# A change to a kernel

A Trainium2 kernel in raw Bass. Each change is traced through the code before it is run; then its result is given, and at the end why.

## The inputs

From the reference program:

~~~python
D_MODEL = 1024
BATCH = 1
SEQ = 512
DEPTH = 2
N_MIXERS = 2
N_MLA_LAYERS = (DEPTH + 1) // 2
N_HGRN_LAYERS = DEPTH // 2
N_NORMS_PER_LAYER = 6
D_FF = 2816
MLA_HEADS = 8
QK_NOPE_DIM = 128
QK_ROPE_DIM = 64
V_HEAD_DIM = 128
Q_LORA_RANK = 256
KV_LORA_RANK = 128
ROPE_THETA = 10000.0
Q_BLOCK = 128
HGRN_HEADS = 8
HGRN_F_DIM = D_MODEL // HGRN_HEADS
HGRN_I_DIM = D_MODEL // HGRN_HEADS
CHUNK = 64
EPS = 1e-6
MAX_POS_OFFSET = 4096
kernel_name = "hybrid_mla_hgrn2_macaron_encoder"
_drawn_inputs = setup_inputs
def setup_inputs(seed: int = 0) -> dict:
    key = jax.random.key(seed)
    ks = jax.random.split(key, 15)
    def w(k, shape, fan_in):
        return jax.random.normal(k, shape, jnp.float32) * fan_in ** -0.5
    def gain(k, shape):
        return 1.0 + 0.05 * jax.random.normal(k, shape, jnp.float32)
    x = jax.random.normal(ks[0], (BATCH, SEQ, D_MODEL), jnp.float32)
    positions = (jnp.arange(SEQ, dtype=jnp.int32)[None, :]
                 + jax.random.randint(ks[1], (BATCH, 1), 0, MAX_POS_OFFSET, dtype=jnp.int32))
    norm_gains = gain(ks[2], (DEPTH, N_NORMS_PER_LAYER, D_MODEL))
    ffn_w_in = w(ks[3], (DEPTH, 2, D_MODEL, 2 * D_FF), D_MODEL)
    ffn_w_out = w(ks[4], (DEPTH, 2, D_FF, D_MODEL), D_FF)
    mla_w_in = w(ks[5], (N_MLA_LAYERS, D_MODEL, Q_LORA_RANK + KV_LORA_RANK + QK_ROPE_DIM), D_MODEL)
    mla_q_norm = gain(ks[6], (N_MLA_LAYERS, Q_LORA_RANK))
    mla_kv_norm = gain(ks[7], (N_MLA_LAYERS, KV_LORA_RANK))
    mla_w_uq = w(ks[8], (N_MLA_LAYERS, Q_LORA_RANK, MLA_HEADS * (QK_NOPE_DIM + QK_ROPE_DIM)), Q_LORA_RANK)
    mla_w_ukv = w(ks[9], (N_MLA_LAYERS, KV_LORA_RANK, MLA_HEADS * (QK_NOPE_DIM + V_HEAD_DIM)), KV_LORA_RANK)
    mla_w_o = w(ks[10], (N_MLA_LAYERS, MLA_HEADS * V_HEAD_DIM, D_MODEL), MLA_HEADS * V_HEAD_DIM)
    hgrn_w_in = w(ks[11], (N_HGRN_LAYERS, D_MODEL, 5 * D_MODEL), D_MODEL)
    hgrn_lower_bound = 0.1 * jax.random.normal(ks[12], (2, DEPTH, HGRN_HEADS * HGRN_F_DIM), jnp.float32)
    hgrn_out_norm = gain(ks[13], (N_HGRN_LAYERS, D_MODEL))
    hgrn_w_o = w(ks[14], (N_HGRN_LAYERS, D_MODEL, D_MODEL), D_MODEL)
    return {"x": x, "positions": positions, "norm_gains": norm_gains,
            "ffn_w_in": ffn_w_in, "ffn_w_out": ffn_w_out,
            "mla_w_in": mla_w_in, "mla_q_norm": mla_q_norm, "mla_kv_norm": mla_kv_norm,
            "mla_w_uq": mla_w_uq, "mla_w_ukv": mla_w_ukv, "mla_w_o": mla_w_o,
            "hgrn_w_in": hgrn_w_in, "hgrn_lower_bound": hgrn_lower_bound,
            "hgrn_out_norm": hgrn_out_norm, "hgrn_w_o": hgrn_w_o}
def setup_inputs(seed=0):
    import zlib
    import numpy as np
    out = dict(_drawn_inputs(seed))
    spreads = {}
    factors = {'hgrn_lower_bound': 8.0}
    for name, (base, spread) in spreads.items():
        noise = np.random.default_rng([zlib.crc32(name.encode()), seed]).standard_normal(out[name].shape)
        drawn = base * np.exp(spread * noise) if base else spread * noise
        out[name] = __import__('jax').numpy.asarray(drawn.astype(out[name].dtype))
    for name, factor in factors.items():
        out[name] = (out[name] * factor).astype(out[name].dtype)
    return out
~~~

## The kernel

This version passes the check below. Parts that the changes do not touch are left out, as marked.

~~~python
from contextlib import ExitStack, contextmanager
import numpy as np
import concourse.bass as bass
from concourse import mybir
F32 = mybir.dt.float32
F32R = mybir.dt.float32r
I32 = mybir.dt.int32
U32 = mybir.dt.uint32
ACT = mybir.ActivationFunctionType
ALU = mybir.AluOpType
AX = mybir.AxisListType.X
P = 128
D_MODEL, SEQ, DEPTH, D_FF = 1024, 512, 2, 2816
HEADS = 8
HALF = HEADS // 2
KB = D_MODEL // P
FB = D_FF // P
TB = SEQ // P
Q_RANK, KV_RANK, ROPE = 256, 128, 64
# ... lines 20 to 40 left out
MADE_TILES = 2
# ... lines 42 to 57 left out
def unit_order():
    order = [("turn", 0, 0), ("turn", 0, 1)]
    for n in range(QUARTERS):
        order += [("64", n, 0), ("128", n, 0), ("256", n, 0), ("256", n, 1), ("keys", n, 0), ("keys", n, 1),
                  ("state", n, 0), ("state", n, 1)]
        if n + 1 < QUARTERS:
            order.append(("turn", n + 1, 0))
        order += [("o", n, 0), ("o", n, 1)]
        if n + 1 < QUARTERS:
            order.append(("turn", n + 1, 1))
    return {unit: n + 1 for n, unit in enumerate(order)}
# ... lines 69 to 78 stand in the diff
HGRN_TILES = QUARTERS * QUARTER_TILES + KB
HGRN_OUT = QUARTERS * QUARTER_TILES
LATE = (HGRN_OUT + RING, HGRN_OUT + RING + 1, HGRN_OUT + RING + 2)
TILES_OF = {"ffn": FFN_TILES, "mla": MLA_TILES, "hgrn": HGRN_TILES}
SUBLAYERS = [("ffn", 0, 0, 1), ("mla", 0, 2, 3), ("ffn", 1, 4, 5),
             ("ffn", 2, 6, 7), ("hgrn", 0, 8, 9), ("ffn", 3, 10, 11)]
PAIRS_FIRST = (ENTRY + EXTRA) // 2
UP_LOOPS = (UP_TILES - ENTRY - EXTRA) // RING
def tile_slots():
    slots, ring = [], 0
    for kind, _, _, _ in SUBLAYERS:
        for t in range(TILES_OF[kind]):
            if ENTRY <= t < ENTRY + EXTRA:
                slots.append(RING + t - ENTRY)
            elif kind == "hgrn" and t in LATE:
                slots.append(RING + EXTRA + t - LATE[0])
            else:
                slots.append(ring % RING)
# ... lines 97 to 109 left out
GROUPS_OF = {"ffn": UP_TILES + KB, "mla": len(MLA_BANKS), "hgrn": HGRN_TILES}
# ... lines 111 to 116 left out
        self.base, self.more = 0, start
# ... lines 118 to 120 left out
    def next(self, n=1):
        self.more += n
        return self.count
class Stream:
    def __init__(self):
        self.tile = 0
    def slot(self):
        self.tile += 1
        return TILE_SLOT[self.tile - 1]
@contextmanager
def loop(engine, times, *rates, stream=None):
    before = [(count.base, count.more) for count, _ in rates]
    first = stream.tile if stream else 0
    with engine.Fori(0, times) as i:
        for (count, per), (base, more) in zip(rates, before):
# ... lines 136 to 139 left out
    for (count, per), (base, more) in zip(rates, before):
        count.base, count.more = base, more + times * per
    if stream:
        assert (stream.tile - first) % RING == 0
        stream.tile = first + times * (stream.tile - first)
def build(nc, x, w_up, w_down, w_mla, w_turned, w_hgrn, columns, consts, positions, out):
    ctx = ExitStack()
    with ctx:
        def sb(name, shape, dt=F32):
            return ctx.enter_context(nc.sbuf_tensor(name, shape, dt))
        def sem(name):
            return ctx.enter_context(nc.semaphore(name))
# ... lines 152 to 156 left out
        xt = sb("xt", [P, KB, SEQ])
        xg_hi = sb("xg_hi", [P, KB, SEQ], F32R)
# ... lines 159 to 168 left out
        root = sb("root", [P, 4 * TB])
        recip = sb("recip", [P, 4 * TB])
        rr_pre = sb("rr_pre", [P, TB])
        t_a = sb("t_a", [P, SEQ])
# ... lines 173 to 226 left out
        def tile_slot(n, at):
            return (nc.alloc_sbuf_tensor_at(f"raw{n}", [P, TILE], F32, offset=at),
                    nc.alloc_sbuf_tensor_at(f"w_lo{n}", [P, TILE], F32R, offset=at),
                    nc.alloc_sbuf_tensor_at(f"w_hi{n}", [P, TILE], F32R, offset=at + 4 * TILE))
        slots = [tile_slot(n, ring_at + n * 8 * TILE) for n in range(RING)]
        slots += [tile_slot(RING + n, arena_at + arena_bytes - (EXTRA - n) * 8 * TILE) for n in range(EXTRA)]
        slots += [tile_slot(RING + EXTRA + n, arena_at + n * 8 * TILE) for n in range(len(LATE))]
        MADE = len(slots)
        slots += [tile_slot(MADE + n, made_at + n * 8 * TILE) for n in range(MADE_TILES)]
        raw, w_lo, w_hi = zip(*slots)
        psum = ctx.enter_context(nc.psum_tensor("psum", [P, 8, SEQ], F32))
        STAT, WIDE = 2, 3
# ... lines 239 to 244 left out
        MASKED_BANK, FIFTH_BANK, UNIT_BANKS = 6, 6, (7, 2)
        TAIL_BANKS = 3, UNIT_BANKS[UNITS % 2]
        cols_in = sem("cols_in")
        const_in = sem("const_in")
        turned_in = sem("turned_in")
        block_made = sem("block_made")
        block_out = sem("block_out")
        made_hi = sem("made_hi")
        made_ready = sem("made_ready")
        pos_in = sem("pos_in")
        x_in = [sem(f"x_in{j}") for j in range(KB)]
        stored = sem("stored")
        raw_full = [sem(f"raw_full{n}") for n in range(RING + EXTRA + len(LATE))]
        hi_made = sem("hi_made")
        w_ready = sem("w_ready")
        lo_made = sem("lo_made")
        w_free = sem("w_free")
        group_done = sem("group_done")
        drained = sem("drained")
        sq_ready = sem("sq_ready")
        sq_added = sem("sq_added")
        pre_sq = sem("pre_sq")
        pre_summed = sem("pre_summed")
        lora_sq = sem("lora_sq")
        stat_done = sem("stat_done")
        root_done = sem("root_done")
# ... lines 271 to 274 left out
        chunk_hi = sem("chunk_hi")
        chunk_ready = sem("chunk_ready")
# ... lines 277 to 284 left out
        zeros_made = sem("zeros_made")
# ... lines 286 to 350 left out
        def _(sp):
            stream = Stream()
            tile = Count()
            def load(src, blocks=8, after=None):
                if after is not None:
                    sp.wait_ge(w_free, after)
                slot = stream.slot()
                tile.more += 1
                sp.dma_start(raw[slot][:, 0:blocks * P], src).then_inc(raw_full[slot], 16)
            def load_ring(src, blocks=8):
                load(src, blocks, tile.count - (RING - 1))
            def load_next(src):
                load(src, 8, tiles_freed_for(stream.tile))
            def load_entry(srcs):
                begin = tile.count
                for n, src in enumerate(srcs):
                    if n < ENTRY:
                        load_next(src)
# ... lines 369 to 378 stand in the diff
            sp.dma_start(pos, positions.to_broadcast([P, SEQ])).then_inc(pos_in, 16)
            for s, (kind, n, _, _) in enumerate(SUBLAYERS):
                if kind == "ffn":
                    if s:
                        load_entry([w_up[n, t] for t in range(ENTRY + EXTRA)])
                    for t in range(ENTRY + EXTRA, ENTRY + EXTRA + RING):
                        load_next(w_up[n, t])
                    with loop(sp, UP_LOOPS - 1, (tile, RING), stream=stream) as i:
                        for j in range(RING):
                            load_ring(w_up[n, i * RING + (ENTRY + EXTRA + RING + j)])
                    for t in range(ENTRY + EXTRA + UP_LOOPS * RING, UP_TILES):
                        load_ring(w_up[n, t])
                    with loop(sp, KB // 4, (tile, 4 * len(DOWN_PARTS)), stream=stream) as i:
# ... lines 392 to 396 left out
                elif kind == "mla":
                    load_entry([w_mla[t] for t in range(ENTRY + EXTRA)])
                    for t in range(ENTRY + EXTRA, MLA_TILES):
                        load_next(w_mla[t])
                else:
                    begin = tile.count
                    load_entry([w_hgrn[t] for t in range(ENTRY + EXTRA)])
                    for t in range(ENTRY + EXTRA, HGRN_TILES):
                        if t in LATE:
                            load(w_hgrn[t], 8, begin + HGRN_OUT - 2)
# ... lines 407 to 409 left out
            for n, j in enumerate(SUMMED_BY_PE):
                sp.wait_ge(x_out, n + 1)
                sp.dma_start(out[j], xt[:, j, :]).then_inc(stored, 16)
            for j in range(len(SUMMED_BY_PE), KB):
                sp.wait_ge(chunk_new, new.next())
                sp.dma_start(out[j], xt[:, j, :]).then_inc(stored, 16)
            sp.wait_ge(stored, 16 * KB)
        @block.gpsimd
        def _(pool):
            stream = Stream()
            hi = Count()
            def split(blocks=8):
                slot = stream.slot()
                pool.wait_ge(hi_made, hi.next())
                n = blocks * P
                pool.tensor_tensor(w_lo[slot][:, 0:n], raw[slot][:, 0:n],
                                   w_hi[slot][:, 0:n].bitcast(F32), ALU.subtract).then_inc(w_ready, 1)
# ... lines 427 to 436 stand in the diff
                            split()
                    for _ in range(UP_TILES - ENTRY - EXTRA - UP_LOOPS * RING):
                        split()
                    with loop(pool, KB // 4, (hi, 4 * len(DOWN_PARTS)), stream=stream):
                        for blocks in 4 * DOWN_PARTS:
                            split(blocks)
                elif kind == "mla":
                    for n in range(MADE_TILES):
                        pool.wait_ge(made_hi, n + 1)
                        pool.tensor_tensor(w_lo[MADE + n][:, :], raw[MADE + n][:, :], w_hi[MADE + n][:, :].bitcast(F32),
                                           ALU.subtract).then_inc(made_ready, 1)
                    for _ in range(ENTRY + EXTRA, MLA_TILES):
                        split()
                else:
                    for _ in range(PAIR):
                        split()
                    skip(HGRN_TILES - ENTRY - EXTRA - PAIR - 1)
                    split()
        @block.tensor
        def _(pe):
            stream = Stream()
            ready = Count()
            lo_ready = Count()
# ... lines 460 to 464 left out
            chunk = Count()
            chunk_h = Count()
# ... lines 467 to 470 left out
            def mm3(ps, w, hi, lo, start, stop):
                slot, at, n = w
                first = pe.matmul(ps, w_hi[slot][:, at:at + n], hi, start=start, stop=False)
                pe.matmul(ps, w_hi[slot][:, at:at + n], lo, start=False, stop=False)
                return first, pe.matmul(ps, w_lo[slot][:, at:at + n], hi, start=False, stop=stop)
            def mm3_w_moving(ps, hi, lo, w, start, stop):
                slot, at, n = w
                first = pe.matmul(ps, hi, w_hi[slot][:, at:at + n], start=start, stop=False)
                pe.matmul(ps, lo, w_hi[slot][:, at:at + n], start=False, stop=False)
                return first, pe.matmul(ps, hi, w_lo[slot][:, at:at + n], start=False, stop=stop)
            def open_tile(by_dve=False):
                if by_dve:
                    pe.wait_ge(lo_made, lo_ready.next())
                else:
                    pe.wait_ge(w_ready, ready.next())
                return stream.slot()
            def tile_before_is_free(instruction):
                if not closed[0]:
                    instruction.then_inc(w_free, 1)
                closed[0] = False
            def close(instruction):
                instruction.then_inc(w_free, 1)
                closed[0] = True
            def open_entry_group(g):
                bank_free.more += 1
                return psum[:, ENTRY_BANKS[g], :]
# ... lines 497 to 504 left out
            def group_into(ps, slot, hi, lo, middle=None, later=None):
                for k in range(KB):
                    first, last = mm3(ps, (slot, k * P, P), hi[:, k, :], lo[:, k, :], k == 0, k == KB - 1)
# ... lines 508 to 513 left out
                last.then_inc(group_done, 1)
            def group(hi, lo, ring=LONG_RING, by_dve=False):
                slot = open_tile(by_dve)
                group_into(open_group(ring), slot, hi, lo)
            def first_of_ring():
                slot = open_tile()
                pe.wait_ge(drained, bank_free.count + 1 - ENTRY - EXTRA)
# ... lines 521 to 525 left out
            def post_statistics():
                pe.wait_ge(sq_added, added.next(KB - 1))
                for b in range(TB):
                    first = pe.matmul(psum[:, STAT, b:b + 1], sqsum[:, b * P:(b + 1) * P], ones[:, 0:1],
# ... lines 530 to 557 left out
            def last_chunk_of_three(tiles, banks):
                k = KB - 1
                at = slice(k * P, k * P + P)
                def high(g):
                    return pe.matmul(banks[g], w_hi[tiles[g]][:, at], xg_hi[:, k, :], start=False, stop=False)
                def low_weights(g):
                    return pe.matmul(banks[g], w_lo[tiles[g]][:, at], xg_hi[:, k, :], start=False, stop=False)
                def low_chunk(g):
                    return pe.matmul(banks[g], w_hi[tiles[g]][:, at], xg_lo[:, k, :], start=False, stop=True)
# ... lines 567 to 569 left out
                low_weights(1)
                pe.wait_ge(chunk_ready, chunk.next())
                low_chunk(0).then_inc(group_done, 1)
                high(2).then_inc(w_free, 1)
                low_chunk(1).then_inc(group_done, 1)
                low_weights(2).then_inc(w_free, 1)
                low_chunk(2).then_inc(group_done, 1)
            def entry_chunks(begins):
                tiles, banks = [], []
                for k in range(KB):
                    if k == 1 and len(begins) == MLA_LORA:
                        weight_products(range(WHILE_ROOT_OF_MLA + WHILE_CHUNK_OF_MLA, MADE_BLOCKS))
                    pe.wait_ge(chunk_hi, chunk_h.next())
                    if k == KB - 1 and len(begins) == MLA_LORA:
                        last_chunk_of_three(tiles, banks)
# ... lines 585 to 587 left out
                    for g in ahead:
                        if k == 0:
                            tiles.append(open_tile(by_dve=g == ENTRY - 1))
                            banks.append(open_entry_group(g))
                            if g == 2 and len(begins) == MLA_LORA:
                                pe.wait_ge(block_out, 1)
                        at = slice(k * P, k * P + P)
                        first = pe.matmul(banks[g], w_hi[tiles[g]][:, at], xg_hi[:, k, :], start=k == 0, stop=False)
                        pe.matmul(banks[g], w_lo[tiles[g]][:, at], xg_hi[:, k, :], start=False, stop=False)
                        if g == k == 0:
                            tile_before_is_free(first)
                    pe.wait_ge(chunk_ready, chunk.next())
                    for g in ahead:
                        pe.matmul(banks[g], w_hi[tiles[g]][:, k * P:k * P + P], xg_lo[:, k, :], start=False, stop=False)
                    for g in range(len(begins)):
                        if begins[g] > k or g in ahead:
                            continue
                        if begins[g] == k:
                            tiles.append(open_tile(by_dve=g == ENTRY - 1))
                            banks.append(open_entry_group(g))
                        for c in range(k + 1) if begins[g] == k else (k,):
                            first, last = mm3(banks[g], (tiles[g], c * P, P), xg_hi[:, c, :], xg_lo[:, c, :],
                                              c == 0, c == KB - 1)
                        if k == KB - 1:
                            if g:
                                first.then_inc(w_free, 1)
                            last.then_inc(group_done, 1)
# ... lines 615 to 673 stand in the diff
                    entry_chunks(begins)
                else:
                    first_entry()
                group_into(open_entry_group(ENTRY), open_tile(by_dve=True), xg_hi, xg_lo, middle=pre_sums)
            def ffn(s):
                entry((0, 0, 0, 2) if s else None)
                for g in range(ENTRY + 1, ENTRY + EXTRA):
                    group_into(open_entry_group(g), open_tile(by_dve=True), xg_hi, xg_lo)
                for _ in LONG_RING:
                    first_of_ring()
                group_loop((UP_LOOPS - 1) * RING, LONG_RING)
                for _ in range(UP_TILES - ENTRY - EXTRA - UP_LOOPS * RING):
                    group(xg_hi, xg_lo)
                made = hidden.count
                hidden.more += FB
                with loop(pe, KB // 4, (ready, 4 * len(DOWN_PARTS)), (bank_free, 4), stream=stream):
                    for j in range(4):
                        ps = open_group(LONG_RING)
                        f = 0
                        for blocks in DOWN_PARTS:
                            slot = open_tile()
                            for b in range(blocks):
                                if j == 0 and (f == 0 or f >= FB - 2):
                                    pe.wait_ge(hidden_ready, made + (f + 1 if f else FB - 2))
                                first, last = mm3(ps, (slot, b * P, P), hid_hi[:, f, :], hid_lo[:, f, :],
                                                  f == 0, f == FB - 1)
                                if b == 0:
                                    tile_before_is_free(first)
                                f += 1
                        last.then_inc(group_done, 1)
# ... lines 704 to 713 left out
            def mla():
# ... lines 715 to 747 left out
                pe.wait_ge(chunk_ready, chunk.next(MLA_LORA))
                chunk_h.more += MLA_LORA
                for t in range(4):
                    if t < MADE_TILES:
                        slot = MADE + t
                        pe.wait_ge(made_ready, t + 1)
                    else:
                        slot = open_tile(by_dve=t == MADE_TILES)
                    for j in range(4):
                        ps = open_next()
                        for k in range(2):
                            first, last = mm3(ps, (slot, (2 * j + k) * P, P), lora_hi[:, k, :], lora_lo[:, k, :],
# ... lines 760 to 762 left out
                        last.then_inc(group_done, 1)
                def scores(i):
                    pair, b = divmod(i, TB)
                    if b == 0:
                        pe.wait_ge(q_stack_made, 2 * (pair + 1))
# ... lines 768 to 770 left out
                    for n in range(2):
# ... lines 772 to 775 left out
                        first = pe.matmul(ps, q_hi[:, h, at], lora_hi[:, 2, :], start=True, stop=False)
# ... lines 777 to 802 left out
                slot = open_tile()
                for j in range(HEADS):
# ... lines 805 to 809 left out
                    first, last = mm3_w_moving(open_next(), lora_hi[:, 2, b * P:(b + 1) * P],
# ... lines 811 to 813 left out
                    last.then_inc(group_done, 1)
# ... lines 815 to 822 left out
                tiles, banks = [], []
                def output_heads(g, heads):
                    for h in heads:
# ... lines 826 to 828 left out
                        first, last = mm3(banks[g], (tiles[g], h * P, P), xg_hi[:, h, :], xg_lo[:, h, :],
# ... lines 830 to 832 left out
                        if h == HEADS - 2 and g:
                            first.then_inc(w_free, 1)
                    if h == HEADS - 1:
                        last.then_inc(group_done, 1)
# ... lines 837 to 849 left out
            def hgrn():
# ... lines 851 to 857 left out
                def project_first(i, by_dve=True):
                    slot = open_tile(by_dve)
# ... lines 860 to 959 left out
                def turn_values(n, j):
                    ps = open_unit()
                    assert units.count == UNIT_COUNT["turn", n, j]
                    pe.wait_ge(drained, first_group + QUARTER_TILES * n + ENTRY + EXTRA + j + 1)
# ... lines 964 to 979 left out
                def output_step(h, tiles, banks, begins=(0, 0, 0, 2)):
                    pe.wait_ge(chunk_ready, chunk.next())
                    for g in range(RING):
# ... lines 983 to 987 left out
                        for c in range(h + 1) if begins[g] == h else (h,):
                            o_hi = xg_hi[:, c, :] if c else o_first[:, 0, :]
                            o_lo = xg_lo[:, c, :] if c else o_first[:, 1, :]
                            first, last = mm3(banks[g], (tiles[g], c * P, P), o_hi, o_lo, c == 0, c == HEADS - 1)
                            if c == g == 0:
                                tile_before_is_free(first)
                        if h == HEADS - 1:
                            if g:
                                first.then_inc(w_free, 1)
                            last.then_inc(group_done, 1)
# ... lines 998 to 1048 left out
                tiles, banks = [], []
# ... lines 1050 to 1067 left out
                def fifth_step(h):
                    o_hi = xg_hi[:, h, :] if h else o_first[:, 0, :]
                    o_lo = xg_lo[:, h, :] if h else o_first[:, 1, :]
                    first, last = mm3(fifth, (fifth_slot, h * P, P), o_hi, o_lo, h == 0, h == HEADS - 1)
                    if h == HEADS - 1:
                        first.then_inc(w_free, 1)
                        last.then_inc(group_done, 1)
# ... lines 1075 to 1100 left out
            pe.wait_ge(zeros_made, 1)
            keep_clock(WHILE_LOADING, t_a)
            for s, (kind, _, _, _) in enumerate(SUBLAYERS):
                if s:
                    post_statistics()
                    if kind == "mla":
                        weight_products(range(WHILE_ROOT_OF_MLA))
                    else:
                        keep_clock(WHILE_ROOT)
                    pe.wait_ge(recip_made, recips.next())
                    widen()
                    if kind == "mla":
                        weight_products(range(WHILE_ROOT_OF_MLA, WHILE_ROOT_OF_MLA + WHILE_CHUNK_OF_MLA))
                    else:
                        keep_clock(WHILE_CHUNK)
# ... lines 1116 to 1118 left out
                elif kind == "mla":
                    mla()
# ... lines 1121 to 1123 left out
            def carry(n, j):
                pe.matmul(psum[:, FINAL_BANKS[n], :], ident, xt[:, j, :], start=True, stop=False)
# ... lines 1126 to 1138 left out
        def _(act):
            stream = Stream()
            raw_in = [Count() for _ in range(RING + EXTRA + len(LATE))]
            out_of_psum = Count()
            added = Count()
            stat = Count()
            wide = Count()
            new = Count()
            silu = Count()
            def hi_part(blocks=8):
                slot = stream.slot()
# ... lines 1150 to 1155 stand in the diff
                if j < KB - 1:
                    act.wait_ge(drained, out_of_psum.next())
                    src = y[:, j, :]
                else:
                    out_of_psum.more += 1
                    act.wait_ge(group_done, groups_to_end[0])
                    src = psum[:, ends[0], :]
                act.activation(sq[:, j % 2, :], src, ACT.Square).then_inc(sq_ready, 1)
            def take_root(parts, bank=STAT):
                act.wait_ge(stat_done, stat.next())
                for at, n, width in parts:
                    last = act.activation(root[:, at:at + n], psum[:, bank, at:at + n], ACT.Sqrt,
# ... lines 1168 to 1170 left out
            def load_roots():
                act.activation(root[:, 4 * TB - 1:4 * TB], eps[:, :], ACT.Sqrt)
            def block_copy(n):
                act.wait_ge(block_made, n + 1)
                act.activation(raw[MADE + n // 2][:, n % 2 * SEQ:n % 2 * SEQ + SEQ], made_bank(n),
                               ACT.Copy).then_inc(block_out, 1)
            def enter_chunks(s, pre):
                groups_to_end[0] += GROUPS_OF[SUBLAYERS[s][0]]
                ends[0] = last_bank[s]
                if s:
                    take_root([(0, TB, D_MODEL)])
                    wide.more += 1
                    added.more += 1
                absorbing = SUBLAYERS[s][0] == "mla"
                if absorbing:
                    block_copy(0)
# ... lines 1187 to 1197 stand in the diff
                        block_copy(j)
                    if s:
                        act.activation(y[:, j, :], xt[:, j, :], ACT.Square).then_inc(pre_sq, 1)
                    if s and j in (4, 6):
                        hi_part()
                if s == 0:
                    for j in range(KB):
                        act.activation(y[:, j, :], xt[:, j, :], ACT.Square).then_inc(pre_sq, 1)
                    hi_part()
                    hi_part()
# ... lines 1208 to 1212 left out
            def silu_gate():
                act.wait_ge(drained, out_of_psum.next())
                act.activation(t_c[:, :], t_a[:, :], ACT.Silu).then_inc(silu_done, 1)
                out_of_psum.more += 1
            def angles():
                act.wait_ge(setup_done, 1)
                act.activation(sin[:, :], t_a[:, :], ACT.Sin)
                act.activation(cos[:, :], t_b[:, :], ACT.Sin)
                act.activation(bound[:, 1:3, :], bound[:, 1:3, :], ACT.Exp).then_inc(angle_made, 1)
            def ffn(s):
# ... lines 1223 to 1228 left out
                per_slot = [(count, 16) for count in raw_in[:RING]]
                with loop(act, UP_LOOPS, (out_of_psum, 4), *per_slot, stream=stream):
                    for _ in range(2):
# ... lines 1232 to 1237 left out
                final = s == len(SUBLAYERS) - 1
                for j in range(KB):
                    if not (final and j == KB - 1):
# ... lines 1241 to 1247 left out
                    if s == 0 and j == 3:
                        act.wait_ge(group_done, UP_TILES)
# ... lines 1250 to 1261 left out
            def mla():
                def evict(g, dst):
                    act.wait_ge(group_done, GROUPS_BEFORE_MLA + g + 1)
                    act.activation(dst, psum[:, MLA_BANKS[g], :], ACT.Copy).then_inc(act_drained, 1)
                def evict_hi(g, dst):
                    act.wait_ge(group_done, GROUPS_BEFORE_MLA + g + 1)
                    act.activation(dst, psum[:, MLA_BANKS[g], :], ACT.Copy).then_inc(head_hi, 1)
                def stack_hi(pair):
                    act.wait_ge(q_rotated, pair + 1)
                    if pair >= 2:
                        act.wait_ge(s_done, 2 * TB * (pair - 1))
                    for n in range(2):
                        rows = slice(ROPE * n, ROPE * n + ROPE)
                        act.activation(q_stack[rows, pair % 2, n, :], q_rope[rows, pair, :], ACT.Copy).then_inc(q_stack_hi, 1)
                for j, dst in enumerate((sq[:, 0, :], sq[:, 1, :], t_c[:, :])):
                    act.wait_ge(group_done, GROUPS_BEFORE_MLA + j + 1)
# ... lines 1278 to 1280 left out
                for n in range(MADE_TILES):
                    act.wait_ge(block_out, 2 * n + 2)
                    act.activation(w_hi[MADE + n][:, :], raw[MADE + n][:, :], ACT.Copy).then_inc(made_hi, 1)
                act.wait_ge(lora_var, 1)
                act.activation(root[:, TB:3 * TB], variance[:, TB:3 * TB], ACT.Sqrt).then_inc(root_done, 1)
                for j in range(MLA_LORA):
                    act.wait_ge(chunk_new, new.next())
                    col = (QN_COL + j) if j < 2 else KVN_COL
                    act.activation(lora_hi[:, j, :], lora[:, j, :], ACT.Copy, scale=cols[:, col:col + 1]).then_inc(chunk_hi, 1)
                act.wait_ge(wide_done, wide.next(3))
                act.activation(r_pre[:, :], psum[:, WIDE, :], ACT.Copy).then_inc(r_ready, 1)
# ... lines 1292 to 1297 left out
                act.activation(k_twice_hi[:, :], t_c[:, :], ACT.Copy).then_inc(k_twice_made, 1)
# ... lines 1299 to 1305 left out
                def turned_out(i, n):
# ... lines 1307 to 1309 left out
                    act.activation(prob_t[:, i % 2, n, :], psum[:, TURN + n, :], ACT.Copy).then_inc(prob_t_ready, 1)
# ... lines 1311 to 1330 left out
            def hgrn():
# ... lines 1332 to 1361 left out
                def cross_keys(n, m):
# ... lines 1363 to 1368 left out
                    act.activation(k_crossed[:, :].rearrange("p (b two m) -> p b two m", two=2, m=m),
                                   crossed(k_lev[n % 2], m), ACT.Copy).then_inc(keys_crossed, 1)
# ... lines 1371 to 1373 left out
                def values_out(n, j):
                    ps = unit().rearrange("p (b v) -> p b v", b=TB)
                    act.activation(v_hgrn[n % 2][:, :, j * P:(j + 1) * P], ps, ACT.Copy).then_inc(unit_out, 1)
# ... lines 1377 to 1388 left out
                def within_128_out():
                    ps = unit().rearrange("p (c t) -> p c t", t=64)
                    act.activation(near[0:64, :, 64:128], ps[0:64], ACT.Copy)
                    act.activation(near[64:128, :, 0:64], ps[64:128], ACT.Copy).then_inc(unit_out, 1)
                def within_256_out():
                    for h in range(PAIR):
                        act.activation(middle[:, h, :], unit(), ACT.Copy).then_inc(unit_out, 1)
                def keys_out(h):
                    act.activation(k_turned[:, h, :], unit(), ACT.Copy).then_inc(unit_out, 1)
                def state_out(h):
                    ps = unit()[:, 0:2 * P].rearrange("p (d v) -> p d v", d=2)
                    act.activation(state[:, h, :, :], ps, ACT.Copy).then_inc(unit_out, 1)
                def o_out(h):
                    ps = unit()
                    act.activation(o_sq[:, h, :], ps, ACT.Square).then_inc(o_squared, 1)
                    act.activation(o_raw[:, h, :], ps, ACT.Copy).then_inc(unit_out, 1)
                def o_hi(head):
# ... lines 1406 to 1408 left out
                    act.activation(dst, y[:, head, :], ACT.Copy).then_inc(chunk_hi, 1)
# ... lines 1410 to 1480 left out
                act.wait_ge(chunk_ready, 5 * KB + MLA_LORA + 1)
                act.activation(xg_hi[:, 0, :], o_first[:, 0, :].bitcast(F32), ACT.Copy)
                act.activation(xg_lo[:, 0, :], o_first[:, 1, :].bitcast(F32), ACT.Copy).then_inc(o_moved, 1)
# ... lines 1484 to 1526 left out
            for n, j in enumerate(SUMMED_BY_PE):
                act.wait_ge(x_summed, n + 1)
                act.activation(xt[:, j, :], psum[:, FINAL_BANKS[n], :], ACT.Copy).then_inc(x_out, 1)
        @block.vector
        def _(dve):
# ... lines 1532 to 1540 left out
            chunk_h = Count()
            chunk = Count()
# ... lines 1543 to 1557 left out
            def reciprocals(n, at=0):
                dve.wait_ge(root_done, root_t.next())
                dve.reciprocal(recip[:, at:at + n], root[:, at:at + n]).then_inc(recip_made, 1)
# ... lines 1561 to 1563 left out
            def gains_of(s, j):
                post = SUBLAYERS[s][3]
                return (half_gain if SUBLAYERS[s][0] == "ffn" else gain)(post, j)
            def normed(j):
                dve.tensor_tensor(t_a[:, :], y[:, j, :], psum[:, WIDE, :], ALU.mult).then_inc(dve_step, 1)
                dve.wait_ge(dve_step, step.next())
            def residual(j, gains):
                dve.scalar_tensor_tensor(xt[:, j, :], t_a[:, :], gains, xt[:, j, :], ALU.mult, ALU.add).then_inc(chunk_new, 1)
                dve.wait_ge(chunk_new, new.next())
            def low_part(j, pre):
                dve.wait_ge(chunk_hi, chunk_h.next())
                dve.scalar_tensor_tensor(xg_lo[:, j, :], xt[:, j, :], gain(pre, j),
                                         xg_hi[:, j, :].bitcast(F32), ALU.mult, ALU.subtract).then_inc(chunk_ready, 1)
                chunk.more += 1
# ... lines 1578 to 1584 stand in the diff
                dve.wait_ge(pre_sq, pre_squared.next(KB))
                half = KB // 2
                while half > 1:
                    dve.tensor_tensor(y[:, 0:half, :], y[:, 0:half, :], y[:, half:2 * half, :], ALU.add).then_inc(dve_step, 1)
                    dve.wait_ge(dve_step, step.next())
                    half //= 2
                dve.tensor_tensor(sqsum[:, :], y[:, 0, :], y[:, 1, :], ALU.add).then_inc(pre_summed, 1)
            def enter_chunks(s, pre):
                if s:
# ... lines 1594 to 1600 stand in the diff
                    if j == 2 and SUBLAYERS[s][0] == "mla":
                        dve.wait_ge(block_made, len(range(0, MADE_BLOCKS, 4)))
                    low_part(j, pre)
                    if j == split_after:
                        split(s, ENTRY - 1)
                    if s and j + 1 < KB:
                        residual(j + 1, gains_of(s - 1, j + 1))
                group_n[0] = 0
                listed[0] = SUBLAYERS[s][0] == "mla"
            def enter_end(s):
                split(s, ENTRY)
                add_squares()
                split(s, ENTRY + 1)
                dve.wait_ge(root_done, root_t.next())
                dve.reciprocal(r_pre[:, :], sqsum[:, :]).then_inc(r_ready, 1)
                fifth[0] = HGRN_OUT + RING if SUBLAYERS[s][0] == "hgrn" else None
                entry_n[0] = ENTRY + EXTRA
                dve.wait_ge(r_ready, r.next())
            def scaled(dst):
                dve.wait_ge(group_done, done.next())
                dve.tensor_tensor(dst, bank(), r_pre[:, :], ALU.mult).then_inc(drained, 1)
                dve.wait_ge(drained, out_of_psum.next())
            def hidden_block(f):
                scaled(t_a[:, :])
# ... lines 1625 to 1630 left out
                dve.tensor_tensor(hid_lo[:, f, :], t_d[:, :], hid_hi[:, f, :].bitcast(F32),
                                                ALU.subtract).then_inc(hidden_ready, 1)
                dve.wait_ge(hidden_ready, hidden.next())
            def output_projection(between=()):
                for j in range(KB):
                    dve.wait_ge(group_done, done.next())
# ... lines 1637 to 1663 left out
            def mla(s):
# ... lines 1665 to 1672 left out
                dve.scalar_tensor_tensor(variance[:, 0:TB], root[:, 0:TB], EPS, root[:, 0:TB], ALU.mult, ALU.mult).then_inc(dve_step, 1)
# ... lines 1674 to 1685 left out
                for j in range(MLA_LORA):
                    dve.wait_ge(chunk_hi, chunk_h.next())
                    col = (QN_COL + j) if j < 2 else KVN_COL
                    dve.scalar_tensor_tensor(lora_lo[:, j, :], lora[:, j, :], cols[:, col:col + 1],
                                             lora_hi[:, j, :].bitcast(F32), ALU.mult, ALU.subtract).then_inc(chunk_ready, 1)
# ... lines 1691 to 1699 left out
                def drain(dst):
                    dve.wait_ge(group_done, done.next())
# ... lines 1702 to 1706 left out
                def low_drain(n, hi, lo):
                    dve.wait_ge(head_hi, n)
                    done.more += 1
                    dve.tensor_tensor(lo, bank(), hi.bitcast(F32), ALU.subtract).then_inc(drained, 1)
                    dve.wait_ge(drained, out_of_psum.next())
                for h in range(HEADS):
# ... lines 1713 to 1717 left out
                    elif h == 5:
                        dve.tensor_tensor(t_c[:, :], t_a[:, :], t_b[:, :], ALU.add).then_inc(k_rotated, 1)
                        dve.wait_ge(k_rotated, 1)
                for j in range(HEADS // 2):
                    dve.wait_ge(group_done, done.next())
                    dve.tensor_tensor(q_rope[:, j, :], bank(), cos[:, :], ALU.mult).then_inc(drained, 1)
                    dve.wait_ge(drained, out_of_psum.next())
                    if j == 0:
                        dve.wait_ge(k_twice_made, 1)
                        dve.tensor_tensor(k_twice_lo[:, :], t_c[:, :], k_twice_hi[:, :].bitcast(F32),
                                          ALU.subtract).then_inc(k_twice_made, 1)
                def stack_lo(pair):
                    for n in range(2):
                        dve.wait_ge(q_stack_hi, 2 * pair + n + 1)
                        rows, others = slice(ROPE * n, ROPE * n + ROPE), slice(ROPE - ROPE * n, 2 * ROPE - ROPE * n)
                        dve.tensor_tensor(q_stack[others, pair % 2, n, :], q_rope[rows, pair, :],
                                          q_stack[rows, pair % 2, n, :].bitcast(F32), ALU.subtract).then_inc(q_stack_made, 1)
# ... lines 1735 to 1738 left out
                for j in range(HEADS // 2):
                    dve.wait_ge(group_done, done.next())
# ... lines 1741 to 1760 left out
                def heads_out(i):
                    pair, b = divmod(i, TB)
# ... lines 1763 to 1766 left out
                    dve.tensor_tensor(xg_lo[:, 2 * pair:2 * pair + 2, at], ps,
                                      xg_hi[:, 2 * pair:2 * pair + 2, at].bitcast(F32), ALU.subtract).then_inc(o_made, 1)
# ... lines 1769 to 1790 left out
            def hgrn(s):
# ... lines 1792 to 1846 left out
                def o_low(head):
                    dve.wait_ge(chunk_hi, chunk_h.next())
                    hi, lo = (xg_hi[:, head, :], xg_lo[:, head, :]) if head else (o_first[:, 0, :], o_first[:, 1, :])
                    dve.tensor_tensor(lo, y[:, head, :], hi.bitcast(F32), ALU.subtract).then_inc(chunk_ready, 1)
# ... lines 1851 to 1964 left out
            def setup():
# ... lines 1966 to 1973 left out
                dve.tensor_scalar(t_d[:, :], t_d[:, :], ROUND, None, ALU.subtract).then_inc(dve_step, 1)
# ... lines 1975 to 1978 left out
                dve.tensor_scalar(t_a[:, :], t_c[:, :], PI_MAX, -PI_MAX, ALU.min, ALU.max).then_inc(dve_step, 1)
# ... lines 1980 to 1992 left out
                dve.tensor_tensor(weight[0], logits[:, 0], top, ALU.subtract).then_inc(dve_step, 1)
                dve.wait_ge(dve_step, step.next())
                dve.tensor_tensor(weight[1], logits[:, 1], top, ALU.subtract).then_inc(setup_done, 1)
            def setup_rest():
# ... lines 1997 to 2009 left out
                dve.tensor_tensor(lb[:, :, :], lb[:, :, :], weight[0], ALU.subtract).then_inc(dve_step, 1)
# ... lines 2011 to 2013 left out
            dve.memset(t_a[:, 0:2 * P], 0.0).then_inc(zeros_made, 1)
# ... lines 2015 to 2053 left out
def lay_out(inputs):
# ... lines 2055 to 2059 left out
    first, second = w_in[:, low:low + ROPE // 2], w_in[:, low + ROPE // 2:]
# ... lines 2061 to 2094 left out
~~~

## The check

Each version is built for the chip and then run in the instruction-level simulator with its race detector on. The run must end, and the outputs must be finite and agree with the reference within bounds. A version can fail by a data race, a semaphore race, a deadlock, NaN or inf, wrong values, a read of memory that it has not written, or a refusal by the build. The simulator fills memory that was never written with NaN and refuses most reads of bytes that still belong to an earlier tile.

## Change 1, to the kernel above

~~~diff
--- before.py
+++ after.py
@@ -69,10 +69,12 @@
 UNIT_COUNT = unit_order()
 UNITS = len(UNIT_COUNT)
 N_CHUNK_SIGNALS = 5 * KB + 3 + KB
-WHILE_LOADING, WHILE_ROOT, WHILE_CHUNK = 11, 1, 5
+WHILE_LOADING, WHILE_ROOT, WHILE_CHUNK = 7, 1, 5
 SUMMED_BY_PE = (0, 1, 2, 3)
 RING = 4
 ENTRY = 4
+PAIRS_OF_CHUNKS = KB // 2
+PIECES = ENTRY * PAIRS_OF_CHUNKS
 EXTRA = 2
 UP_TILES, DOWN_TILES = 2 * FB, KB * len(DOWN_PARTS)
 FFN_TILES = UP_TILES + DOWN_TILES
@@ -369,10 +371,15 @@
                     else:
                         load(src, 8, begin)
             sp.dma_start(cols[:, :], columns).then_inc(cols_in, 16)
-            for j in range(0, KB, 2):
-                load(w_up[0, j // 2])
-                for k in (j, j + 1):
-                    sp.dma_start(xt[:, k, :], x[k]).then_inc(x_in[k], 16)
+            first_slots = [stream.slot() for _ in range(ENTRY)]
+            tile.more += ENTRY
+            for q in range(PAIRS_OF_CHUNKS):
+                at = slice(2 * q * P, 2 * (q + 1) * P)
+                for g in range(ENTRY):
+                    if g == 1:
+                        for k in (2 * q, 2 * q + 1):
+                            sp.dma_start(xt[:, k, :], x[k]).then_inc(x_in[k], 16)
+                    sp.dma_start(raw[first_slots[g]][:, at], w_up[0, g, :, at]).then_inc(raw_full[first_slots[g]], 16)
             sp.dma_start(const[:, :], consts).then_inc(const_in, 16)
             for n in range(EXTRA):
                 load(w_up[0, ENTRY + n])
@@ -427,10 +434,20 @@
             def skip(n):
                 hi.more += n
                 stream.tile += n
+            first_slots = [stream.slot() for _ in range(ENTRY)]
+            for q in range(PAIRS_OF_CHUNKS):
+                at = slice(2 * q * P, 2 * (q + 1) * P)
+                for slot in first_slots:
+                    pool.wait_ge(hi_made, hi.next())
+                    pool.tensor_tensor(w_lo[slot][:, at], raw[slot][:, at], w_hi[slot][:, at].bitcast(F32),
+                                       ALU.subtract).then_inc(w_ready, 1)
             for s, (kind, _, _, _) in enumerate(SUBLAYERS):
-                for _ in range(ENTRY - 1):
-                    split()
-                skip(1 + EXTRA)
+                if s:
+                    for _ in range(ENTRY - 1):
+                        split()
+                    skip(1 + EXTRA)
+                else:
+                    skip(EXTRA)
                 if kind == "ffn":
                     with loop(pool, UP_LOOPS, (hi, RING), stream=stream):
                         for _ in range(RING):
@@ -615,59 +632,40 @@
             def first_entry():
                 tiles, banks = [], []
                 def high(g, c):
-                    pe.matmul(banks[g], w_hi[tiles[g]][:, c * P:c * P + P], xg_hi[:, c, :], start=c == 0, stop=False)
-                def low_weights(g, chunks):
-                    for c in chunks:
-                        pe.matmul(banks[g], w_lo[tiles[g]][:, c * P:c * P + P], xg_hi[:, c, :], start=False, stop=False)
+                    return pe.matmul(banks[g], w_hi[tiles[g]][:, c * P:c * P + P], xg_hi[:, c, :], start=c == 0, stop=False)
+                def low_weights(g, c):
+                    pe.matmul(banks[g], w_lo[tiles[g]][:, c * P:c * P + P], xg_hi[:, c, :], start=False, stop=False)
                 def low_chunk(g, c):
                     return pe.matmul(banks[g], w_hi[tiles[g]][:, c * P:c * P + P], xg_lo[:, c, :], start=False,
                                      stop=c == KB - 1)
-                def low_chunks(c, begin=0, end=ENTRY):
-                    if not begin:
-                        pe.wait_ge(chunk_ready, chunk.next())
-                    for g in range(begin, end):
-                        low_chunk(g, c)
-                for g in range(ENTRY):
-                    pe.wait_ge(hi_made, g + 1)
-                    tiles.append(stream.slot())
-                    banks.append(open_entry_group(g))
-                    for c in range(2 * g):
-                        high(g, c)
-                    for c in (2 * g, 2 * g + 1):
-                        pe.wait_ge(chunk_hi, chunk_h.next())
-                        for m in range(g + 1):
-                            high(m, c)
-                    if g == 0:
-                        low_chunks(0, 0, 1)
-                    elif g == 1:
+                for q in range(PAIRS_OF_CHUNKS):
+                    pair = (2 * q, 2 * q + 1)
+                    final = q == PAIRS_OF_CHUNKS - 1
+                    for g in range(ENTRY):
+                        pe.wait_ge(hi_made, ENTRY * q + g + 1)
+                        if q == 0:
+                            tiles.append(stream.slot())
+                            banks.append(open_entry_group(g))
+                        for c in pair:
+                            if g == 0:
+                                pe.wait_ge(chunk_hi, chunk_h.next())
+                            high(g, c)
+                    if not final:
+                        for c in pair:
+                            pe.wait_ge(chunk_ready, chunk.next())
+                            for g in range(ENTRY):
+                                low_chunk(g, c)
+                    for g in range(ENTRY):
                         pe.wait_ge(w_ready, ready.next())
-                        low_weights(0, range(4))
-                        low_chunks(0, 1, 2)
-                        low_chunks(1, 0, 2)
-                    elif g == 2:
-                        low_weights(0, (4, 5))
-                        pe.wait_ge(w_ready, ready.next())
-                        low_weights(1, range(6))
-                        low_chunks(0, 2, 3)
-                        low_chunks(1, 2, 3)
-                        low_chunks(2, 0, 3)
-                        low_chunks(3, 0, 3)
-                low_weights(0, (6, 7))
-                low_weights(1, (6, 7))
-                pe.wait_ge(w_ready, ready.next())
-                low_weights(2, range(KB))
-                for c in range(4):
-                    low_chunks(c, 3)
-                low_chunks(4)
-                low_chunks(5)
-                pe.wait_ge(lo_made, lo_ready.next())
-                low_weights(ENTRY - 1, range(KB))
-                pe.wait_ge(chunk_ready, chunk.next(2))
-                for g in range(ENTRY):
-                    first = low_chunk(g, KB - 2)
-                    if g:
-                        first.then_inc(w_free, 1)
-                    low_chunk(g, KB - 1).then_inc(group_done, 1)
+                        for c in pair:
+                            low_weights(g, c)
+                    if final:
+                        pe.wait_ge(chunk_ready, chunk.next(2))
+                        for g in range(ENTRY):
+                            first = low_chunk(g, KB - 2)
+                            if g:
+                                first.then_inc(w_free, 1)
+                            low_chunk(g, KB - 1).then_inc(group_done, 1)
                 closed[0] = False
             def entry(begins):
                 if begins:
@@ -1150,6 +1148,14 @@
                 act.wait_ge(raw_full[slot], raw_in[slot].next(16))
                 n = blocks * P
                 act.activation(w_hi[slot][:, 0:n], raw[slot][:, 0:n], ACT.Copy).then_inc(hi_made, 1)
+            def first_piece(g, q):
+                slot = first_slots[g]
+                at = slice(2 * q * P, 2 * (q + 1) * P)
+                act.wait_ge(raw_full[slot], raw_in[slot].next(16))
+                act.activation(w_hi[slot][:, at], raw[slot][:, at], ACT.Copy).then_inc(hi_made, 1)
+            first_slots = [stream.slot() for _ in range(ENTRY)]
+            act.wait_ge(zeros_made, 1)
+            act.activation(root[:, 0:1], t_a[:, 0:1], ACT.Copy)
             def square_y(j):
                 if j >= 2:
                     act.wait_ge(sq_added, added.next())
@@ -1187,11 +1193,14 @@
                 for j in range(KB):
                     if s == 0:
                         if j % 2 == 0:
-                            hi_part()
+                            first_piece(0, j // 2)
                         act.wait_ge(x_in[j], 16)
                     else:
                         act.wait_ge(chunk_new, new.next())
                     act.activation(xg_hi[:, j, :], xt[:, j, :], ACT.Copy, scale=gain(pre, j)).then_inc(chunk_hi, 1)
+                    if s == 0 and j % 2:
+                        for g in range(1, ENTRY):
+                            first_piece(g, j // 2)
                     if s and j == 0:
                         hi_part()
                     if absorbing and 0 < j <= 3:
@@ -1578,7 +1587,7 @@
             def split(s, t):
                 n = sum(TILES_OF[kind] for kind, _, _, _ in SUBLAYERS[:s]) + t
                 slot = TILE_SLOT[n]
-                dve.wait_ge(hi_made, n + 1)
+                dve.wait_ge(hi_made, n + 1 + PIECES - ENTRY)
                 dve.tensor_tensor(w_lo[slot][:, :], raw[slot][:, :], w_hi[slot][:, :].bitcast(F32),
                                   ALU.subtract).then_inc(lo_made, 1)
             def add_squares():
@@ -1594,7 +1603,7 @@
                     post_norm()
                     normed(0)
                     residual(0, gains_of(s - 1, 0))
-                split_after = KB - 2 if not s else KB - 1 if SUBLAYERS[s][0] == "mla" else 2
+                split_after = None if not s else KB - 1 if SUBLAYERS[s][0] == "mla" else 2
                 for j in range(KB):
                     if s and j + 1 < KB:
                         normed(j + 1)
~~~

### Trace

1. Hunks in order.
 - Constants: `WHILE_LOADING` goes 11 to 7; `PAIRS_OF_CHUNKS` = 4; `PIECES` = 16.
 - SP: the first four `w_up[0]` tiles arrive as 16 DMAs of [128, 256] fp32 into slots 0..3. Each adds 16 to `raw_full[slot]`, with the `x` loads interleaved.
 - GpSimd: 16 piecewise subtractions, each adding 1 to `w_ready`; the first sublayer then does `skip(EXTRA)`.
 - PE: `first_entry` is rewritten over `hi_made`, `chunk_hi`, `chunk_ready`, `w_ready`, four entry banks, `w_free` and `group_done`.
 - ACT: `first_piece`, plus an early copy from `t_a` to `root[:, 0:1]`.
 - ACT `enter_chunks`: pieces replace `hi_part` for s = 0.
 - DVE: the `hi_made` threshold shifts by 12; `split_after` is None for s = 0.

2. SP addresses. For q = 0, 1, 3 `at` is 0:256, 256:512 and 768:1024, so four pieces fill 1024 columns. The source `w_up[0, g, :, at]` and the destination both have 128 partitions and 256 columns. Every column of slots 0..3 is written once. `first_slots` takes four stream slots and `tile.more += ENTRY` keeps the tile count, so the EXTRA loads still go to tiles 4 and 5. Addresses are sound.

3. `hi_made` numbering. ACT emits, for each q, piece 0 at j = 2q, then pieces 1, 2, 3 after j = 2q + 1. Values are 1..4 for q = 0, 5..8 for q = 1 and 13..16 for q = 3. PE waits on `ENTRY * q + g + 1`: 1..4 first, 9..12 at q = 2, 13..16 last. GpSimd walks q outside and slots inside with `hi.next()`, so its numbers match. The two s = 0 `hi_part()` calls give 17 and 18. DVE waits for n = 4 and 5 at `n + 1 + PIECES - ENTRY` = 17 and 18, and GpSimd's `skip(EXTRA)` moves its count to 18. The numbers agree.

4. `w_ready` and `lo_made`. GpSimd raises `w_ready` to 16 and PE calls `ready.next()` 4 × 4 = 16 times. The s = 0 DVE split of tile 3 is gone (`j == None` never holds), and PE's `lo_made` wait in `first_entry` is gone too. `open_tile(by_dve=True)` for tile 4 now waits for 1, which `split(s, ENTRY)` supplies. These counts close.

5. Does the in-place layout hurt? `raw{n}` and `w_lo{n}` share `offset=at`. GpSimd overwrites raw columns of piece q only after `hi_made` says ACT has read that piece, and the DMAs still in flight write other columns. If a piece has truly landed, nothing clashes here; whether it has landed depends on `raw_full`.

6. PE arithmetic. At q = 0, `high(g, 0)` has start=True once in each of four separate banks. Chunks 0..5 get `low_chunk` before `low_weights`; 6 and 7 get it last, and c = 7 has stop=True. Each (g, c) has all three products. `chunk_hi` advances only at g = 0, which precedes the other g in PE order. `chunk_ready` advances six times singly and then by 2, so 8. `w_free` gets three increments and `group_done` four, with `closed[0] = False` left for tile 3, as in the removed code. PE is complete.

7. Could the finer interleaving block? SP issues these loads with no wait. ACT needs piece (0, q), then `x_in[2q]` and `x_in[2q+1]`, then pieces 1..3; all were issued unconditionally. DVE `low_part` needs `chunk_hi`; PE needs ACT, GpSimd and DVE, none of which waits for PE inside the printed entry. No cycle appears.

8. The early ACT copy. It waits on `zeros_made`, raised by `dve.memset(t_a[:, 0:2 * P], 0.0)`, so column 0 is initialized. Its `root` target is rewritten later by ACT itself. Could a DVE write to `t_a` overtake the read? Where `setup()` is called is left out. A write after any `low_part` would be ordered through `chunk_hi`, which ACT raises after the copy. This stays undecided and carries little weight.

9. Now `raw_full`. Slot 0 receives pieces q = 0, 1, 2, 3, each `.then_inc(raw_full[first_slots[g]], 16)`, with nothing between them that waits. All four can be in flight. ACT waits on `raw_in[slot].next(16)`: 16, 32, 48, 64. Can another piece's increments meet the wait for 16?

10. These DMAs are issued from SP, and each destination has 128 partitions, so each spreads over 16 engines. The Trainium skill's page on DMA says each engine posts its own +1 as its share lands, engines finish independently, and two DMAs in flight on one semaphore can satisfy a threshold before the first has fully landed. Concretely, engines 0..14 finish piece 0 while engine 0 also finishes piece 1: 15 + 1 = 16. ACT then reads `raw[slot][:, 0:256]` while engine 15's partitions are still unwritten. Sharing one queue does not help, because the same page denies FIFO completion per issuing engine.

11. Did the old code have this? The removed `load(w_up[0, j // 2])` issued one DMA per slot, and ring reloads wait for `w_free` first, so one DMA at a time was outstanding per `raw_full`. `x_in` is one semaphore per chunk. `stored` collects several DMAs, but its printed wait is for the total, 16 * KB, which no subset can meet. The intermediate thresholds 16, 32 and 48 on unordered increments are new. Only 64 is unambiguous.

12. Does another wait repair it? Before `first_piece(0, 0)` ACT waits only on `zeros_made` and whatever precedes it. For g = 1..3 it also waits on `x_in`, but SP issues those DMAs before pieces 1..3 of the same q, so they order nothing about these pieces or later ones. The conflict remains for each of the four slots.

13. Weighing. Counts, banks and shapes all balance, so a hang or a systematic numeric error is unlikely. The fault is a set of waits that increments of different in-flight DMAs can meet. The unordered read of `raw` is its consequence, so a semaphore race should be reported ahead of a data race. A pass remains possible if the checker treats DMAs of one queue as finishing in order. The forecast is a semaphore race on `raw_full` at the first pieces.

Verdict before the run: it fails with a semaphore race (chance of passing: 20 in 100).

### Result

The version failed with a semaphore race.

~~~text
SemaphoreRace: Activation (I-8597) waits for semaphore $117 raw_full0 >= 16, which can be met by SP (I-119) (incremented it to 16) and also by SP (I-125) (incremented it to 32): on hardware the wait may pass after either.
~~~

## Trying a fix

Step 10 found it: `raw_full0` >= 16 is Activation's I-8597; SP's I-119 and I-125 are slot 0's pieces for q = 0 and 1. Slots 1 to 3 share the slip. Each later piece needs its own semaphore; SP waits would serialize the loads.

~~~diff
--- before.py
+++ after.py
@@ -258,4 +258,5 @@
         stored = sem("stored")
         raw_full = [sem(f"raw_full{n}") for n in range(RING + EXTRA + len(LATE))]
+        later_full = [[sem(f"later_full{g}_{q}") for q in range(1, PAIRS_OF_CHUNKS)] for g in range(ENTRY)]
         hi_made = sem("hi_made")
         w_ready = sem("w_ready")
@@ -380,5 +381,6 @@
                         for k in (2 * q, 2 * q + 1):
                             sp.dma_start(xt[:, k, :], x[k]).then_inc(x_in[k], 16)
-                    sp.dma_start(raw[first_slots[g]][:, at], w_up[0, g, :, at]).then_inc(raw_full[first_slots[g]], 16)
+                    landed = later_full[g][q - 1] if q else raw_full[first_slots[g]]
+                    sp.dma_start(raw[first_slots[g]][:, at], w_up[0, g, :, at]).then_inc(landed, 16)
             sp.dma_start(const[:, :], consts).then_inc(const_in, 16)
             for n in range(EXTRA):
@@ -1152,5 +1154,8 @@
                 slot = first_slots[g]
                 at = slice(2 * q * P, 2 * (q + 1) * P)
-                act.wait_ge(raw_full[slot], raw_in[slot].next(16))
+                if q:
+                    act.wait_ge(later_full[g][q - 1], 16)
+                else:
+                    act.wait_ge(raw_full[slot], raw_in[slot].next(16))
                 act.activation(w_hi[slot][:, at], raw[slot][:, at], ACT.Copy).then_inc(hi_made, 1)
             first_slots = [stream.slot() for _ in range(ENTRY)]
~~~

Every piece wait now has exactly one DMA able to meet it, and `raw_full` returns to 16 per tile, so `raw_in` stays in step for reloads. Twelve semaphores are added; the total rests partly on left-out lines, but there is likely room. A second fault could show in the early copy from `t_a`, whose later writers are partly left out. The printed counts balance, so a pass is likely. Chance of passing: 85 in 100.

The patched version passed the check.

The run confirms that separate counts cure the race; the patched version was not run on a chip. The patch adds no wait, so a slot's four pieces can still be in flight together, and it gives up only twelve more semaphores. That these fit, and that the early copy from `t_a` is ordered, rested partly on left-out lines; the check passed with both.

## Why change 1 failed

The rule is from the Trainium skill's DMA page: where several DMAs in flight share one semaphore, a count below their total does not tell which of them has landed, because early engine completions of one fill the count of another. A chip could be harmed: ACT could copy part of `raw` before all partitions had landed. Before the change, one `load` per slot at entry, and the `w_free` wait before each printed ring reload, kept the counts apart.

The trace in hindsight. The forecast was right. Steps 9 and 10 decided it, and both hold. Step 8 was left open on the unseen call of `setup()`; the patched version keeps the early copy from `t_a` and passes, so the checker found no fault in it. Step 12 left open what precedes `first_piece` on ACT; the message shows that nothing there ordered the increments. The partial-landing case of 15 + 1 was not run: the message reports whole increments to 16 and 32.

To carry over. When one load is cut into several DMAs, check whether they still share a semaphore and are awaited at intermediate multiples of 16; unless a wait separates them, each in-flight piece needs its own semaphore, or only the total may be awaited.
